# A change to a kernel

A Trainium2 kernel in raw Bass. Each change is traced through the code before it is run; then its result is given, and at the end why.

## The inputs

From the reference program:

~~~python
D_MODEL = 1024
BATCH = 1
SEQ = 512
DEPTH = 2
MIX_WIDTH = D_MODEL
PLE_DIM = 256
QBLOCK = 128
EPS = 1e-6
W_A = MIX_WIDTH // 4
POOL_WINDOWS = (2, 4, 8, 16)
N_POOL_GROUPS = 4
POOL_GC = W_A // N_POOL_GROUPS
W_B = MIX_WIDTH - W_A
DV_B = 128
H_B = W_B // DV_B
DK_B = DV_B // 2
B_ROT = DK_B // 4
ROPE_THETA = 500000.0
W_C = MIX_WIDTH // 2
DV_C = 128
H_C = W_C // DV_C
D_NOPE = 128
D_ROPE = 64
DQK_C = D_NOPE + D_ROPE
Q_LORA = 256
KV_LORA = 128
MLA_THETA = 10000.0
W_D = MIX_WIDTH - W_C
DK_D = 128
DV_D = 128
H_D = W_D // DV_D
CONV_K = 4
CHUNK = 64
CONV_CH = H_D * (2 * DK_D + DV_D)
EVEN_WIDTHS = (W_A, W_A, 2 * H_B * DK_B, 2 * H_B * DK_B, H_B * DV_B, W_B)
ODD_WIDTHS = (Q_LORA, KV_LORA, D_ROPE, W_C, CONV_CH, H_D, H_D, W_D)
N_MIXERS = 2
N_META = 16
BLOCK = 128
NEG_INF = -1e30
FOX_HEADS = 16
FOX_HEAD_DIM = D_MODEL // FOX_HEADS
FOX_IN = 3 * D_MODEL + FOX_HEADS
FOX_FORGET_BIAS = 2.0
HG_HEADS = 8
HG_KEY_DIM = 128
HG_VAL_DIM = D_MODEL // HG_HEADS
TOP_K = 2
def setup_inputs(seed=0):
    out = dict(first_inputs(seed))
    for name, value in second_inputs(seed + 1).items():
        if name != "x":
            out[name + "_2"] = value
    return out
def setup_inputs(seed=0):
    import zlib
    import numpy as np
    out = dict(_drawn_inputs(seed))
    spreads = {}
    factors = {'ev_pool_scale': 7.374,
     'ev_q_norm': 5.483,
     'ev_k_norm': 5.06,
     'ev_subln': 4.211,
     'od_q_a_norm': 8.0,
     'od_kv_a_norm': 8.0,
     'od_q_norm': 8.0,
     'od_k_norm': 8.0,
     'od_a_log': 2.766,
     'od_o_norm': 7.001,
     'meta_tokens_2': 3.446,
     'fox_norm_2': 6.846,
     'fox_b_f_2': 4.09,
     'fox_q_norm_2': 6.543,
     'fox_k_norm_2': 8.0,
     'hg_norm_2': 5.93,
     'hg_b_f_2': 29.049,
     'hg_lb_logits_2': 4.099,
     'hg_o_norm_2': 8.0,
     'moe_norm_2': 3.715,
     'moe_b_grp_2': 8.0,
     'moe_b_rt_2': 5.928}
    for name, (base, spread) in spreads.items():
        noise = np.random.default_rng([zlib.crc32(name.encode()), seed]).standard_normal(out[name].shape)
        drawn = base * np.exp(spread * noise) if base else spread * noise
        out[name] = jnp.asarray(drawn.astype(out[name].dtype))
    for name, factor in factors.items():
        out[name] = (out[name] * factor).astype(out[name].dtype)
    return out
~~~

## The kernel

This version passes the check below. Parts that the changes do not touch are left out, as marked.

~~~python
import math
import concourse.bass as bass
import numpy as np
from concourse import mybir
from collections import namedtuple
from contextlib import ExitStack
F32 = mybir.dt.float32
I32 = mybir.dt.int32
ALU = mybir.AluOpType
ACT = mybir.ActivationFunctionType
AX = mybir.AxisListType
P = 128
D = 1024
KD = D // P
SEQ, META = 512, 16
# ... lines 16 to 19 left out
XT = [1, 2, 3, 4]
# ... lines 21 to 25 left out
DQK = DNOPE + DROPE
HD = 4
FH, FD = 16, 64
HG = 8
NEXP, GROUPS, EPG, DFF = 32, 4, 8, 512
ROWS = 64
# ... lines 32 to 34 left out
def host_constants():
# ... lines 36 to 46 left out
    pairs = lambda b: (j[:, None] // (2 * b) == j[None, :] // (2 * b)) & (j[:, None] // b % 2 == 0) & (j[None, :] // b % 2 == 1)
# ... lines 48 to 57 left out
    c["steps"] = np.tile(ROWS * np.arange(1, 9, dtype=np.float64), (P, 1))
# ... lines 59 to 63 left out
    at, out = {}, []
    n = 0
    for k, v in c.items():
        at[k] = (n, v.shape[1])
# ... lines 68 to 73 left out
    def up(self, step=1):
        self.count += step
        return self.sem, step
    def at(self, n):
        return self.sem, self.base + n
    def last(self):
        return self.at(self.count)
class Program:
# ... lines 82 to 86 left out
        self.hT = sb("hidden_T", [P, KD, TOKENS])
# ... lines 88 to 94 left out
        self.arena = sb("arena", [P, self.arena_cols])
        self.psum = ctx.enter_context(nc.psum_tensor("psum", [P, 8, 512], F32))
        self.top = 0
        self.stop = 0
        self.chunks, self.slots, self.turns, self.earlier = [], [], [], []
# ... lines 100 to 106 left out
    def sig(self, *names):
        out = []
        for n in names:
            if n not in self.signals:
                self.signals[n] = Signal(self.sem(n))
            s = self.signals[n]
            s.base += s.count
            s.count = 0
            out.append(s)
        return out if len(out) > 1 else out[0]
# ... lines 117 to 119 left out
    def gain(self, n):
        return self.gains[:, n * KD:(n + 1) * KD]
    def take(self, *shape):
        n = int(np.prod(shape))
        ap = self.arena[:, self.top:self.top + n]
        self.top += n
        assert self.top <= self.arena_cols, (self.top, self.arena_cols)
        if len(shape) == 2:
            ap = ap.rearrange("p (a b) -> p a b", a=shape[0])
        if len(shape) == 3:
            ap = ap.rearrange("p (a b c) -> p a b c", a=shape[0], b=shape[1])
        return ap
# ... lines 132 to 134 left out
        earlier = [i for i in range(n) if self.slots[i] == slot]
# ... lines 136 to 143 left out
    def weights(self, n):
        _, k, w = self.chunks[n]
        return self.ring[:, self.slots[n], 0:k * w].rearrange("p (k w) -> p k w", k=k)
    def weights_wait(self, pe, n):
        pe.wait_ge(self.ring_in[self.slots[n]], 16 * self.turns[n])
    def chunk_used(self, n, signal):
        self.used[n] = (signal.sem, signal.base + signal.count)
    def feed(self, sp, upto):
        upto = min(upto, len(self.chunks))
        while self.fed < upto:
            n = self.fed
            src, k, w = self.chunks[n]
            if self.earlier[n] is not None:
                sp.wait_ge(*self.used[self.earlier[n]])
            at = 0
            for part in src if isinstance(src, list) else [src]:
                cols = part.shape[-1]
                sp.dma_start(self.weights(n)[:, :, at:at + cols], part.rearrange("(k p) w -> p k w", p=P)).then_inc(self.ring_in[self.slots[n]], 16)
                at += cols
            self.fed += 1
def row_of_all(ap1d, n):
    return ap1d.rearrange("(a n) -> a n", a=1).to_broadcast([P, n])
def stage_load_norm(g, gain, ring_upto):
# ... lines 167 to 181 left out
    sq, rows = g.take(2, D), g.take(4, D)
# ... lines 183 to 271 left out
    g.top = mark
# ... lines 273 to 275 left out
    rows = g.a["y_rows"][(NEXP - 2) * ROWS:].rearrange("(p n) (two c) -> p (n two) c", p=P, c=512)
    sp.dma_start(rows, zeros.to_broadcast([P, (OVER + 2) * ROWS // P * 2, 512])).then_inc(*g.y_rows_zeroed.up(16))
def zero_result_rows(g, sp):
    rows = g.a["y_rows"][0:(NEXP - 2) * ROWS].rearrange("(p n) c -> p (n c)", p=P).rearrange("p (m c) -> p m c", c=384)
# ... lines 280 to 282 left out
def inverse_root(g, pool, out, sums, scale, chain, done, times=None):
# ... lines 284 to 294 left out
        last = nc.tensor.matmul(out, l, r, start=i == 0, stop=i == len(left) - 1)
# ... lines 296 to 299 left out
    for _ in range(times):
# ... lines 301 to 319 left out
def stage_out(g, tiles, chunks, ring_upto, src=None, scratch=None, ahead=None):
# ... lines 321 to 326 left out
    grid = lambda ap, a: ap.rearrange("p (a b) -> p a b", a=a)
    flat_T, flat_S, flat_first, flat_few = scratch or (g.take(4 * 2048), g.take(8 * 512), g.take(1024), g.take(512 if leading else 0))
    T = [grid(flat_T[:, 2048 * n:2048 * n + 2048], 4) for n in range(4)]
    S = [[grid(flat_S[:, 512 * (4 * p + n):512 * (4 * p + n) + 512], 4) for n in range(4)] for p in range(2)]
    first = grid(flat_first, 2)
    if leading:
        few, part = grid(flat_few[:, 0:256], KD), grid(flat_few[:, 256:512], 2)
    pairs = [(1, 2), (3, 4)]
    rows = [row_blocks(src, pair) for pair in pairs]
    cols = weight_blocks(g, chunks)
    bank = lambda n: g.psum[:, n, :]
# ... lines 338 to 340 left out
    at = {job: i + 1 for i, job in enumerate(order)}
# ... lines 342 to 346 left out
    with nc.Block() as block:
        @block.tensor
        def _(pe):
# ... lines 350 to 369 left out
            def few_rows(half):
                pe.wait_ge(*padded.at(2))
                few_rows_by_weights(nc, bank(4 + 3 * half)[:, 0:P], few, g.weights(chunks[half])).then_inc(*gathered.up())
# ... lines 373 to 377 left out
            g.weights_wait(pe, chunks[0])
# ... lines 379 to 382 left out
            g.weights_wait(pe, chunks[1])
# ... lines 384 to 402 left out
        def _(pool):
            if leading:
                nc.gpsimd.memset(few[:, :, META:], 0.0).then_inc(*padded.up())
                nc.gpsimd.tensor_copy(few[:, :, 0:META], g.hT[:, :, 0:META]).then_inc(*padded.up())
            for p in range(2):
                pool.wait_ge(*copied.at(p + 1))
                for i, half in ((0, 1), (1, 0), (1, 1)):
                    dst = out(p, i, half)
                    nc.gpsimd.tensor_tensor(dst, dst, first[:, p, :], ALU.add).then_inc(*shared.up())
        @block.scalar
        def _(act):
# ... lines 414 to 416 left out
            for p in range(2):
                act.wait_ge(*ready.at(at[1, p]))
                nc.scalar.activation(first[:, p, :], A(p), ACT.Copy).then_inc(*copied.up())
# ... lines 420 to 422 left out
        def _(dve):
# ... lines 424 to 451 left out
            def take(n, p):
                i, half = {2: (0, 0), 6: (0, 1), 5: (1, 1), 7: (1, 1), 3: (0, 1), 4: (1, 0)}[n]
                dve.wait_ge(*ready.at(at[n, p]))
                if n in (6, 4, 5):
                    dve.wait_ge(*shared.at(3 * p + {6: 1, 4: 2, 5: 3}[n]))
                if n == 3:
                    dve.wait_ge(*added.at(taken_at[6, p]))
                if n == 7:
                    dve.wait_ge(*added.at(taken_at[5, p]))
                dst = out(p, i, half)
                nc.vector.tensor_tensor(dst, dst, where[n](p), ALU.add).then_inc(*added.up())
            g.weights_wait(dve, chunks[0])
            g.weights_wait(dve, chunks[1])
# ... lines 465 to 468 left out
            if leading:
                for half in range(2):
                    dve.wait_ge(*gathered.at(3 + half))
                    dst = g.h[0:META, 0, 512 * half:512 * half + 512]
                    nc.vector.tensor_tensor(dst, dst, g.psum[0:META, 4 + 3 * half, :], ALU.add).then_inc(*led.up())
# ... lines 474 to 503 stand in the diff
    taken_at = {job: i + 1 for i, job in enumerate(takes)}
    sums = [(0, 0), (0, 1), (0, 2), (0, 3), (1, 0), (1, 1), (1, 2), (1, 3)]
    complete = {1: 4, 2: 5, 3: 7, 4: 8}
    with nc.Block() as block:
        @block.tensor
        def _(pe):
            def turn(kind, t):
                n = TILES[t][1]
                if kind == "norm":
                    pe.wait_ge(*scaled.at(nth[t] + 1))
                for half in range(2):
# ... lines 515 to 517 left out
                    for c in range(4 * half, 4 * half + 4):
                        src = rows[0:n, nth[t] % 2, c * P:(c + 1) * P] if kind == "norm" else g.h[0:n, t, c * P:(c + 1) * P]
                        last = nc.tensor.transpose(g.psum[:, 6 + half, (c % 4) * P:(c % 4) * P + n], src, g.c("identity")[0:n, 0:n])
                    last.then_inc(*transposed.up())
            def product(n, p):
                if n == 1:
                    pe.wait_ge(*moved.at(2 * turn_at["raw", pairs[p][0]] + 1))
                if n == 2:
                    pe.wait_ge(*moved.at(2 * turn_at["raw", pairs[p][0]] + 2))
# ... lines 527 to 550 left out
            def project(e):
                p, _, i, half = blocks[e]
                a = TILES[pairs[p][i]][0] - META
                if e >= 2:
                    pe.wait_ge(*multiplied.at(e - 1))
                w = g.weights(proj_chunk)
                products(nc, bank(4 + e % 2), [pT[:, k, a:a + P] for k in range(2)], [w[:, k, 512 * half:512 * half + 512] for k in range(2)]).then_inc(*proj_ready.up())
            for s in steps:
                if s == steps[-1]:
                    pe.wait_ge(*multiplied.at(len(blocks) - 1))
                    hold(g, bank(4 + len(blocks) % 2), 4)
                if s[0] == "turn":
                    turn(*s[1:])
                elif s[0] == "proj":
                    if s[1] == 0:
                        g.weights_wait(pe, proj_chunk)
                        pe.wait_ge(*p_in.at(16))
                    project(s[1])
                else:
                    if s == (1, 0):
                        g.weights_wait(pe, chunks[0])
                    product(*s)
                    if s == (4, 0):
# ... lines 574 to 583 stand in the diff
            def copy(p):
                act.wait_ge(*ready.at(at[1, p]))
                nc.scalar.activation(first[:, p, :], bank(p), ACT.Copy).then_inc(*copied.up())
            def sigmoid(e):
                p, n, i, half = blocks[e]
                if n == 2:
                    act.wait_ge(*ready.at(at[2, p]))
                    nc.scalar.activation(gates[:, e, :], bank(p), ACT.Sigmoid).then_inc(*gated.up())
                else:
                    act.wait_ge(*taken.at(taken_at[n, p]))
                    nc.scalar.activation(gates[:, e, :], gates[:, e, :], ACT.Sigmoid).then_inc(*gated.up())
            def square(t):
# ... lines 596 to 600 left out
                nc.scalar.activation(sq[0:n, :], g.h[0:n, t, :], ACT.Square, accum_out=ss[0:n, nth[t]:nth[t] + 1]).then_inc(*squared.up())
            def scale(t):
                n = TILES[t][1]
                act.wait_ge(*rooted.at(nth[t] + 1))
                if nth[t] >= 2:
                    act.wait_ge(*transposed.at(2 * turn_at["norm", (few + list(XT))[nth[t] - 2]] + 2))
                nc.scalar.activation(rows[0:n, nth[t] % 2, :], g.h[0:n, t, :], ACT.Copy, scale=rs[0:n, nth[t]:nth[t] + 1]).then_inc(*scaled.up())
            for t in few:
                square(t)
# ... lines 610 to 625 left out
            square(4)
            scale(4)
        @block.vector
        def _(dve):
            def move(kind, t):
                a, n = TILES[t]
                for half in range(2):
                    dve.wait_ge(*transposed.at(2 * turn_at[kind, t] + half + 1))
                    src = bank(6 + half).rearrange("p (c n) -> p c n", c=4)[:, :, 0:n]
                    dst = g.hT[:, 4 * half:4 * half + 4, a:a + n]
                    if kind == "norm":
                        nc.vector.tensor_tensor(dst, src, gain[:, 4 * half:4 * half + 4].unsqueeze(2).to_broadcast([P, 4, n]), ALU.mult).then_inc(*moved.up())
                    else:
                        nc.vector.tensor_copy(dst, src).then_inc(*moved.up())
            def row_sum(p, i):
                (a11, a12), (a21, a22) = row_blocks(g.hT, pairs[p])
                s = S[p]
                if i == 0:
                    dve.wait_ge(*moved.at(2 * turn_at["raw", pairs[p][1]] + 2))
# ... lines 645 to 648 left out
            def take(n, p):
                dve.wait_ge(*ready.at(at[n, p]))
                dve.wait_ge(*copied.at(p + 1))
                dst = value(p, {6: 3, 5: 7}.get(n, n))
                if n in (7, 3):
                    dve.wait_ge(*taken.at(taken_at[{7: 5, 3: 6}[n], p]))
# ... lines 655 to 662 stand in the diff
            row_sum(0, 1)
            move("raw", 3)
            move("raw", 4)
# ... lines 666 to 668 left out
            for t in few:
                move("norm", t)
            multiply(1)
            for p in range(2):
                for n in (6, 5, 7, 3, 4):
# ... lines 674 to 682 stand in the diff
        @block.gpsimd
        def _(pool):
            def root(t):
                n, i = TILES[t][1], nth[t]
                pool.wait_ge(*squared.at(i + 1))
                inverse_root(g, pool, rs[0:n, i:i + 1], ss[0:n, i:i + 1], 1.0 / D, chain, rooted)
            def add(e):
                p, _, i, half = blocks[e]
                pool.wait_ge(*multiplied.at(e + 1))
                dst = g.h[:, pairs[p][i], 512 * half:512 * half + 512]
                nc.gpsimd.tensor_tensor(dst, dst, gates[:, e, :], ALU.add).then_inc(*added.up())
# ... lines 694 to 698 left out
            g.weights_wait(pool, chunks[0])
            g.weights_wait(pool, chunks[1])
# ... lines 701 to 715 left out
    g.top = mark
def stage_even_in(g, chunks, ring_upto):
# ... lines 718 to 725 left out
    g.pooling = pooling = Pooling(g)
# ... lines 727 to 731 left out
    gain = g.take(2, 64)
    sq, qn = g.take(2, 384), g.take(2, 384)
# ... lines 734 to 737 left out
    S = [[g.take(4, P) for _ in range(4)] for _ in range(2)]
    rows = [row_blocks(g.hT, pair) for pair in PAIRS]
# ... lines 740 to 743 left out
    bank = lambda n: g.psum[:, n, 0:384]
# ... lines 745 to 762 left out
        r, half = C[n]
# ... lines 764 to 774 left out
    with nc.Block() as block:
# ... lines 776 to 873 left out
        def _(act):
            def square(i):
# ... lines 876 to 983 left out
            def take(m, n, p):
                dst = value(m, {6: 3, 5: 7}.get(n, n), p)
                dve.wait_ge(*ready.at(made_at[m, n, p]))
                dve.wait_ge(*copied.at(copied_at(m, p)))
                if n in (7, 3):
                    dve.wait_ge(*taken.at(taken_at(m, {7: 5, 3: 6}[n], p)))
                v.tensor_tensor(dst, dst, where[n](p), ALU.add).then_inc(*taken.up())
# ... lines 991 to 1071 left out
        def _(pool):
# ... lines 1073 to 1100 left out
            pooling.windows(pool)
    g.top = mark
def rotate(g, pool, x1, x2, cos, sin, tmp, groups, half, gchain, done):
# ... lines 1104 to 1106 left out
    if done.count:
        pool.wait_ge(*done.last())
# ... lines 1109 to 1115 left out
    op(x2, t[2], t[3], ALU.add).then_inc(*done.up())
class Pooling:
    def __init__(self, g):
        self.g = g
        self.loaded, self.zeroed, self.pooled, self.mixed, self.chain, self.done = g.sig(
            "pool_weights_loaded", "padding_zeroed", "pooled", "pool_product_ready", "gpsimd_step", "pool_gated")
# ... lines 1122 to 1127 stand in the diff
        sp.dma_start(self.scale, a["ev_pool_scale"].rearrange("a (n p) -> p (a n)", p=P), allow_slow_non_contiguous=True).then_inc(*self.loaded.up(16))
        first, width = self.g.const_at["pool"]
        sp.dma_start(self.factors, a["constants"][:, first:first + width].rearrange("p (n t) -> p n t", n=2)).then_inc(*self.loaded.up(16))
# ... lines 1131 to 1165 left out
            products(self.g.nc, self.g.psum[:, 5 + 2 * n, :], [self.wp[:, n, :]], [self.s[:, n, 0, 16:]]).then_inc(*self.mixed.up())
    def gate(self, dve):
        g = self.g
# ... lines 1169 to 1175 stand in the diff
    scored, peaked, expd, inverted, combined, turned, placed, mixed, taken, squared, rooted, rows_ready, rows_turned, rows_placed, chain, gchain, gated = g.sig(
# ... lines 1177 to 1182 stand in the diff
    free = pooling.factors.rearrange("p a n -> p (a n)")
    o, osq = [g.take(WB), free[:, 2 * DVB:2 * DVB + WB]], free[:, 0:2 * DVB].rearrange("p (a n) -> p a n", a=2)
    so = g.take(2, HB)
    jobs = [(t, h) for t in range(4) for h in range(HB)]
    N = len(jobs)
# ... lines 1188 to 1193 stand in the diff
            def scores(j):
                t, h = jobs[j]
# ... lines 1196 to 1208 left out
            def values(j):
                t, h = jobs[j]
                pe.wait_ge(*placed.at(j + 1))
                if j >= 2:
                    pe.wait_ge(*taken.at(j - 1))
                products(nc, mix_slot(j), [aT[:, j % 2, k * P:(k + 1) * P] for k in range(t + 1)], [g.e_v[:, k, h * DVB:(h + 1) * DVB] for k in range(t + 1)]).then_inc(*mixed.up())
            def turn_rows(t, half):
                pe.wait_ge(*rows_ready.at(t + 1))
                if 2 * t + half > 0:
                    pe.wait_ge(*rows_placed.at(2 * t + half))
# ... lines 1219 to 1228 stand in the diff
                    turn(j - 3)
                if 4 <= j < N + 4:
                    if j == 4:
                        pe.wait_ge(*pooling.done.at(2))
                    values(j - 4)
                if j >= 14 and (j - 14) % HB in (0, 2):
# ... lines 1235 to 1242 stand in the diff
            for j in range(N + 6):
                if j < N:
                    t, h = jobs[j]
# ... lines 1246 to 1249 left out
                if 1 <= j < N + 1:
                    second = sc[:, (j - 1) % 4, 1, 0:cw(jobs[j - 1][0])]
                    act.wait_ge(*inverted.at(j))
                    nc.scalar.activation(second, second, ACT.Copy, scale=coef[:, (j - 1) % 4:(j - 1) % 4 + 1]).then_inc(*weighted.up())
# ... lines 1254 to 1268 left out
        def _(pool):
            for t in range(4):
                gate = hv(g.e_bg[:, t, :])
                nc.gpsimd.tensor_tensor(gate, gate, subln.unsqueeze(1).to_broadcast([P, HB, DVB]), ALU.mult).then_inc(*gated.up())
# ... lines 1273 to 1285 left out
        def _(dve):
# ... lines 1287 to 1300 left out
            def take(j):
                t, h = jobs[j]
                dve.wait_ge(*mixed.at(j + 1))
                if h == 0 and t >= 2:
                    dve.wait_ge(*rows_turned.at(2 * (t - 1)))
                v.tensor_scalar(o[t % 2][:, h * DVB:(h + 1) * DVB], mix_slot(j), inv[:, j % 6, 0:1], None, ALU.mult).then_inc(*taken.up())
# ... lines 1307 to 1310 left out
                dve.wait_ge(*chain.last())
                dve.wait_ge(*gated.at(t + 1))
                v.tensor_tensor(r, r, g.e_bg[:, t, :], ALU.mult).then_inc(*rows_ready.up())
# ... lines 1314 to 1323 stand in the diff
                    take(j - 5)
                if j >= 13 and (j - 13) % HB == 0 and j < N + 10:
                    finish_rows((j - 13) // HB)
                if j >= 15 and (j - 15) % HB in (0, 2):
                    place_rows((j - 15) // HB, (j - 15) % HB // 2)
    g.top = mark
def plan_odd(g):
    w = g.a["od_w_in"][0]
    chunks = [g.plan([w[:, 0:448], w[:, 2496:2504]], KD, 456)]
    chunks += [g.plan(w[:, 960 + 512 * n:1472 + 512 * n], KD, 512) for n in range(3)]
    chunks += [g.plan(w[:, 448:960], KD, 512), g.plan(w[:, 2504:3016], KD, 512)]
    up = [g.plan(g.a["od_w_uq"][0], 2, HC * DQK), g.plan(g.a["od_w_ukv"][0], 1, 1024)]
    out = [g.plan(g.a["od_w_out"][0][:, 512 * n:512 * n + 512], KD, 512) for n in range(2)]
    return chunks, up, out
def odd_layer(g, plans):
    chunks, up, out = plans
    g.top = 0
# ... lines 1341 to 1351 left out
    g.top = keep
    stage_delta(g, chunks[5], up[0], out[0] + 4)
    g.top = 0
    stage_out(g, XT, out, out[1] + 4)
def stage_odd_in(g, chunks, ring_upto):
# ... lines 1357 to 1366 left out
    sq = g.take(2, SEQ)
# ... lines 1368 to 1373 left out
    junk, low = g.take(4, 384), g.take(4, 384)
# ... lines 1375 to 1381 left out
    S = [[g.take(4, P) for _ in range(4)] for _ in range(2)]
# ... lines 1383 to 1392 left out
        r, half = C[n]
# ... lines 1394 to 1401 left out
    with nc.Block() as block:
        @block.tensor
        def _(pe):
# ... lines 1405 to 1411 left out
            def block_product(n, i):
                if n == 1:
                    if i % 2 == 0:
                        g.weights_wait(pe, chunks[1 + i // 2])
# ... lines 1416 to 1554 left out
        def _(pool):
# ... lines 1556 to 1570 left out
            pairs = low_ss.rearrange("p (t n) -> p n t", n=2)
# ... lines 1572 to 1594 left out
        def _(dve):
            v = nc.vector
            fl = lambda n: tmp[:, n, :].rearrange("p (t h) -> p t h", t=4)
            def gates(f):
# ... lines 1599 to 1624 left out
            def take(n, i):
                dst = spot({6: 3, 5: 7}.get(n, n), i)
                dve.wait_ge(*made.at(made_at[n, i]))
                dve.wait_ge(*copied.at(3 * i + 3))
                if n in (7, 3):
                    dve.wait_ge(*taken.at(taken_at({7: 5, 3: 6}[n], i)))
                v.tensor_tensor(dst, dst, where(n, i), ALU.add).then_inc(*taken.up())
# ... lines 1632 to 1684 left out
    g.top = mark
def stage_mla(g, up, gates, ring_upto):
# ... lines 1687 to 1696 left out
    scored, peaked, expd, map_turned, map_placed, mixed, rows_turned, rows_placed, inverted, taken, padded = g.sig(
        "scores_ready", "row_peaks", "probabilities", "maps_transposed", "first_map_placed",
        "mixed_ready", "rows_transposed", "rows_placed", "totals_inverted", "mixed_taken", "padding_zeroed")
    gain = [g.small[:, 320:512], g.take(DQK)]
# ... lines 1701 to 1703 left out
    sq = g.take(2, 2, DQK)
# ... lines 1705 to 1711 left out
    pT = g.o_low.rearrange("p t n -> p (t n)")[:, 0:1024].rearrange("p (a n) -> p a n", a=2)
# ... lines 1713 to 1716 left out
    pieces = {i: range(2 * i, 2 * i + 2) if i < 8 else range(3 * i - 8, 3 * i - 5) for i in range(12)}
    pieces[12], pieces[13] = range(28, 30), range(30, 32)
# ... lines 1719 to 1725 left out
    with nc.Block() as block:
# ... lines 1727 to 1853 left out
        def _(act):
            def square(i):
# ... lines 1856 to 1954 left out
            def take(j):
                t, h = jobs[j]
                dve.wait_ge(*mixed.at(j + 1))
                if h == 0 and t >= 2:
                    dve.wait_ge(*rows_turned.at(t - 1))
                w = total[:, j % 4:j % 4 + 1]
                v.reciprocal(w, w).then_inc(*inverted.up())
                dve.wait_ge(*inverted.last())
                v.scalar_tensor_tensor(o[:, t % 2, h * P:(h + 1) * P], value_bank(j), w, g.o_cgate[:, t, h * P:(h + 1) * P], ALU.mult, ALU.mult).then_inc(*taken.up())
# ... lines 1964 to 2014 left out
    g.top = mark
def stage_delta(g, gate_chunk, low_chunk, ring_upto):
# ... lines 2017 to 2027 left out
    mixed, started, outs, squared, rooted, normed, rows_turned, rows_placed = g.sig(
# ... lines 2029 to 2039 left out
    S, r, vn = (cut(shared, 512 * n, HD, P) for n in range(3))
# ... lines 2041 to 2052 left out
    blocks = lambda n, w: g.psum[:, n, 0:8 * w].rearrange("p (q w) -> p q w", q=8)
    eight = lambda x: slice(8 * x, 8 * x + 8)
    rows = lambda i: slice(32 * i, 32 * i + 32)
    bc = lambda ap: ap.unsqueeze(2).to_broadcast([P, HD, P])
    bank = lambda x, n: 2 * x + (n + 1) % 2
    other = lambda x, n: 2 * x + n % 2
    nth = lambda x, n: 2 * (n - 1) + x + 1
    half = lambda n, x: 2 * n + x + 1
# ... lines 2061 to 2064 left out
    with nc.Block() as block:
        @block.tensor
        def _(pe):
# ... lines 2068 to 2085 left out
            def first(x):
# ... lines 2087 to 2156 left out
            def update(n, x):
                if n == 0:
                    pe.wait_ge(*gate_out.at(3 + x))
                pe.wait_ge(*news.at(half(n, x)))
                for h in (2 * x, 2 * x + 1):
                    last = mm(H4(g.psum[:, 4 + x, :])[:, h % 2, :], kd[:, n, h, :], vn[:, h, :], start=True, stop=True)
                last.then_inc(*upds.up())
# ... lines 2164 to 2330 left out
        def _(pool):
# ... lines 2332 to 2363 left out
            for n in range(NCH):
                gate = H4(g.o_dgate[:, n, :])
# ... lines 2366 to 2372 left out
        def _(dve):
# ... lines 2374 to 2385 left out
            def first(x):
# ... lines 2387 to 2472 left out
    g.top = mark
# ... lines 2474 to 2476 left out
    chunks = [g.plan(w[:, 512 * n:512 * n + 512], KD, 512) for n in range(6)]
# ... lines 2478 to 2480 left out
    forget, chunks, out = plans
    g.top = 0
# ... lines 2483 to 2487 left out
def stage_fox_in(g, forget, chunks, ring_upto):
# ... lines 2489 to 2492 left out
    logits, gate, achain, cum_ready, cum_stored, padded, scaled_gain = g.sig(
# ... lines 2494 to 2499 left out
    gain = g.take(2, FD)
    sq, qn = g.take(2, 512), g.take(2, 512)
# ... lines 2502 to 2510 left out
    S = [spare[0:4], [ap[:, 0:512].rearrange("p (k n) -> p k n", k=4) for ap in (xs, ys, os)] + [spare[4]]]
    rows = [[[g.hT[:, 4 * k:4 * k + 4, P * t:P * t + P] for k in range(2)] for t in pair] for pair in PAIRS]
# ... lines 2513 to 2516 left out
    bank = lambda n: g.psum[:, n, :]
# ... lines 2518 to 2537 left out
        r, half = C[n]
# ... lines 2539 to 2546 left out
        r, half = (4, p) if n == "few" else C[n]
# ... lines 2548 to 2791 left out
            def take(m, n, p):
                dst = value(m, {6: 3, 5: 7}.get(n, n), p)
                dve.wait_ge(*ready.at(made_at[m, n, p]))
                dve.wait_ge(*copied.at(copied_at(m, p)))
                if n in (7, 3):
                    dve.wait_ge(*taken.at(taken_at(m, {7: 5, 3: 6}[n], p)))
                v.tensor_tensor(dst, dst, where[n](p), ALU.add).then_inc(*taken.up())
# ... lines 2799 to 2886 left out
    g.top = mark
# ... lines 2888 to 2905 left out
    sc, pT = g.take(4, 2, SEQ), g.take(2, 2, SEQ)
# ... lines 2907 to 3105 left out
    g.top = mark
# ... lines 3107 to 3110 left out
        self.layer = layer
        self.second = b
        self.up = [a, b, two_slots(0), two_slots(2)] if layer else [two_slots(0), a, b, two_slots(2)]
# ... lines 3114 to 3124 left out
        for half in range(2):
# ... lines 3126 to 3145 left out
        self.layer, self.a = layer, g.a
        self.w = g.take(KD, GROUPS + NEXP)
        self.bias = g.take(GROUPS + NEXP)
        self.gain = g.expert_gains[:, layer]
# ... lines 3150 to 3159 left out
        g.top = 0
        self.layer, self.tiles = layer, XT if layer else ALLT
# ... lines 3162 to 3168 left out
        self.weights = ExpertWeights(g, layer)
        self.router = Router(g, layer)
        self.top = g.top
# ... lines 3172 to 3177 left out
        self.scratch = block_sums, row_sums, first, rest[1]
# ... lines 3179 to 3183 left out
        g.top = self.top
        weights, tiles, places = self.weights, self.tiles, (self.gw, self.dest, self.slot, self.over)
# ... lines 3186 to 3188 left out
        g.top = 0
Route = namedtuple("Route", "sync tensor scalar gpsimd vector gates overflow overflow_slots rows_written fetched_rows used_rows rows_used")
def stage_route(g, tiles, keep, router, weights, gw, dest, slot, over, fetches):
# ... lines 3192 to 3201 left out
    gain = router.gain.rearrange("p k j -> p (k j)")
# ... lines 3203 to 3288 left out
        nc.tensor.matmul(C_by_expert, g.c("before"), by_expert, start=True, stop=False)
# ... lines 3290 to 3300 left out
        def take(side):
            act.wait_ge(*ready.at(T - 1 + side))
            cols, src = sides[side]
            nc.scalar.activation(turned_logits[part[1], cols, :], src[part[1], :, :], ACT.Copy).then_inc(*taken_a.up())
# ... lines 3305 to 3352 left out
        def take(side):
            dve.wait_ge(*ready.at(T - 1 + side))
            cols, src = sides[side]
            dve.wait_ge(*blank.at(2))
            v.tensor_copy(turned_logits[part[0], cols, :], src[part[0], :, :]).then_inc(*taken_v.up())
# ... lines 3358 to 3378 left out
        grid = lambda ap: ap.rearrange("p t (g e) -> p t g e", g=GROUPS)
# ... lines 3380 to 3412 left out
    def gates(dve):
# ... lines 3414 to 3425 left out
        v.tensor_tensor(bg, cnt.unsqueeze(2).to_broadcast([P, NEXP, 8]), g.c("steps").unsqueeze(1).to_broadcast([P, NEXP, 8]), ALU.is_gt).then_inc(*chain.up())
# ... lines 3427 to 3469 left out
def stage_experts(g, layer, tiles, keep, gw, dest, slot, over, weights, gains, route, finish, fetches):
# ... lines 3471 to 3485 left out
    gain = gains.rearrange("p k j -> p (k j)")
    up, down = weights.up, weights.down
# ... lines 3488 to 3509 left out
        return nc.vector.tensor_tensor(slot[:, :, 0:T], slot[:, :, 0:T], g.c("steps")[:, n:n + 1].unsqueeze(2).to_broadcast([P, 2, T]), ALU.subtract)
# ... lines 3511 to 3546 left out
        both = [m[:, :, ROWS * n:ROWS * n + ROWS].unsqueeze(2).to_broadcast([P, T, 2, ROWS]) for m in (match0, match1)]
# ... lines 3548 to 3558 left out
        _, t, k = jobs[n]
# ... lines 3560 to 3567 left out
    done, ma, oh, up_l, down_l, tu, rp, ur, si, ga, hT_, ps, pr, tv = g.over_sems
# ... lines 3569 to 3581 left out
    with nc.Block() as block:
# ... lines 3583 to 3616 left out
        def _(pe):
# ... lines 3618 to 3638 left out
            def fetching_pair(i):
                p, first, second = 3 * i + 1, 2, 3
# ... lines 3641 to 3664 left out
            def last_pair():
                p = PAIRS - 1
                first, second = NEXP - 2, NEXP - 1
# ... lines 3668 to 3939 left out
    for sig in (onehot, stepped, *turned, *placed):
        sig.count = PAIRS
    for b in range(3):
        for sig in up_in[b]:
            sig.count = 16 * len(range(b, NEXP, 3))
    for sig in dn_in:
        sig.count = 16 * PAIRS
# ... lines 3947 to 3949 left out
    for sig in (up_ready, hid, silu, h_turned, h_placed, dn_ready, y_placed):
        sig.count = NEXP
    g.top = mark
# ... lines 3953 to 3958 left out
def finish_norm(g, tiles, gain, ring_upto, weights):
# ... lines 3960 to 3964 left out
    rows = flat[:, 0:2 * D].rearrange("p (a n) -> p a n", a=2)
    sq = flat[:, 2 * D:3 * D]
    ss, rs = flat[:, 3 * D:3 * D + 5], flat[:, 3 * D + 8:3 * D + 13]
    def feed(sp, sems, up_ready, slots):
        if slots == 2:
            sp.wait_ge(sems[5], 16 * g.gathers)
            sp.wait_ge(up_ready.sem, up_ready.base + NEXP - 1)
        while g.fed < ring_upto and g.slots[g.fed] < slots:
            g.feed(sp, g.fed + 1)
# ... lines 3974 to 3986 left out
    def scalar(act):
        def square(i):
# ... lines 3989 to 4023 left out
def finish_store(g, tiles):
    added, stored = g.sig("residual_added", "output_stored")
    out = g.a["out"].rearrange("b (t p) d -> p (b t) d", p=P)
    def feed(sp, sems, up_ready, slots):
        pass
# ... lines 4029 to 4043 left out
def plan_hg(g):
    w = g.a["hg_w_in_2"][0]
    first = len(g.chunks) % 4
    column = {"q": 0, "f": D, "v": 2 * D, "g": 3 * D}
    chunks = {}
    for kind, half, slot in (("q", 0, 0), ("q", 1, 1), ("f", 0, 2), ("f", 1, 3), ("v", 0, 0), ("g", 0, 1), ("v", 1, 0), ("g", 1, 1)):
        a = column[kind] + 512 * half
        chunks[kind, half] = g.plan(w[:, a:a + 512], KD, 512, (first + slot) % 4)
# ... lines 4052 to 4055 left out
    chunks, out = plans
    g.top = 0
# ... lines 4058 to 4061 left out
def stage_hg(g, chunks, out):
    nc = g.nc
    ready, freed, vfreed, loaded, bound, exps, sig, kept, logs, chain, cumd = g.sig(
        "product_ready", "bank_read_by_scalar", "bank_read_by_vector", "layer_vectors_loaded", "exp_inputs", "gate_exps", "forget_sigmoids", "keys_ready",
        "log_gates", "vector_step", "gates_cumulated")
    padded, parted, turned, few_in = g.sig("padding_zeroed", "parts_placed", "heads_transposed", "few_values_loaded")
    subbed, exped, used, producted, maskd, summed, blocks, assembled = g.sig(
# ... lines 4069 to 4080 left out
    A, kT, on, S, kTm, osq = cut(s3, 0, 2, SEQ), cut(s3, 1024, 2, SEQ), cut(s3, 2048, 2, SEQ), cut(s3, 3072, 2, P), cut(s3, 3328, 2, P), cut(s3, 3584, 4, P)
# ... lines 4082 to 4086 left out
    gain = g.small[:, 498:499]
    first_decay = g.small[:, 512:640].rearrange("p (h t) -> p h t", h=HG)
    masks = g.c("masks").rearrange("p (e t) -> p e t", e=6)
    bank = lambda n: g.psum[:, n, :]
# ... lines 4091 to 4095 left out
    first = g_v[:, 4, 0:768].rearrange("p (a n) -> p a n", a=3)
# ... lines 4097 to 4126 left out
    pieces = {}
    for it, more in dense.items():
        pieces[it] = [(len(units) + i, k) for i in range(len(more)) for k in range(KD)]
# ... lines 4130 to 4155 left out
    with nc.Block() as block:
# ... lines 4157 to 4369 left out
        def _(act):
# ... lines 4371 to 4418 left out
            def square(h):
# ... lines 4420 to 4499 left out
        def _(dve):
# ... lines 4501 to 4527 left out
            def mask(h):
# ... lines 4529 to 4531 left out
                grid = lambda ap: ap.rearrange("p (e c t) -> p e c t", e=6, c=4)
# ... lines 4533 to 4552 left out
            def gate(h):
# ... lines 4554 to 4577 left out
            def take(n, i):
                r, half = {6: (0, 1), 5: (1, 1), 7: (1, 1), 3: (0, 1), 4: (1, 0)}[n]
                dst = spot(i, r, half)
                dve.wait_ge(*made.at(made_at[n, i]))
                dve.wait_ge(*copied.at(i + 1))
                if n in (7, 3):
                    dve.wait_ge(*taken.at(taken_at({7: 5, 3: 6}[n], i)))
                v.tensor_tensor(dst, dst if n in (7, 3) else first[:, i % 3, :], where(n, i), ALU.add).then_inc(*taken.up())
# ... lines 4586 to 4632 left out
            for it in range(ITS):
                for s in range(8):
                    if (it, s) == (0, 5):
                        dve.wait_ge(*cumd.at(8))
                        v.tensor_tensor(first_decay, g_b[:, :, META - 1:META].to_broadcast([P, HG, META]), g_b[:, :, 0:META], ALU.subtract).then_inc(*kept.up())
# ... lines 4638 to 4646 left out
                    if s == 1 and it >= 3:
                        gate(it - 3)
# ... lines 4649 to 4654 left out
                    for u in ends.get(8 * it + s - 1, []):
                        if by_vector(u):
                            evict(u)
def plan_first_half(g):
    a = g.a
    even = [g.plan(a["ev_w_in"][0][:, 0:512], KD, 512)] + [g.plan(a["ev_w_in"][0][:, 512 + 384 * n:896 + 384 * n], KD, 384) for n in range(8)]
    even_out = [g.plan(a["ev_w_out"][0][:, 512 * n:512 * n + 512], KD, 512) for n in range(2)]
    return even, even_out
def plan_ple(g, layer):
    proj = g.plan(g.a["ple_w_proj"][layer], 2, D)
    return [g.plan(g.a["ple_w_gate"][layer][:, 512 * n:512 * n + 512], KD, 512) for n in range(2)], proj
def build(nc, a, const_at):
    with ExitStack() as ctx:
        g = Program(nc, ctx, a, const_at)
        plans = {}
        plans["even"] = plan_first_half(g)
        plans["ple0"] = plan_ple(g, 0)
        plans["odd"] = plan_odd(g)
        plans["ple1"] = plan_ple(g, 1)
        plans["fox"] = plan_fox(g)
        plans["hg"] = plan_hg(g)
# ... lines 4676 to 4686 stand in the diff
        experts = fox_layer(g, plans["fox"])
        experts.run(g, plans["hg"][0]["f", 1] + 1)
        experts = hg_layer(g, plans["hg"])
# ... lines 4690 to 4696 left out
def kernel(**inputs):
# ... lines 4698 to 4702 left out
    at, constants = host_constants()
    laid = {name: _np.ascontiguousarray(inputs[name]) for name in _INS}
    laid["p_T"] = _np.ascontiguousarray(_np.transpose(_np.asarray(inputs["p"])[:, 0], (0, 2, 1)))
    laid["od_conv_T"] = _np.ascontiguousarray(_np.transpose(_np.asarray(inputs["od_conv_w"])[0], (1, 0)))
    laid["ev_pool_w"] = _np.ascontiguousarray(_np.asarray(inputs["ev_pool_w"])[0])
    norms = _np.concatenate([_np.asarray(inputs[n]).reshape(-1, D) for n in ("norm_g", "fox_norm_2", "hg_norm_2", "moe_norm_2")])
# ... lines 4709 to 4713 left out
    args["out"] = nc.dram_tensor("out_0", (1, SEQ, D), F32, kind="ExternalOutput").ap()
    args["x_rows"] = nc.dram_tensor("expert_rows_in", (SLOTS, D), F32).ap()
# ... lines 4716 to 4720 left out
~~~

## The check

Each version is built for the chip and then run in the instruction-level simulator with its race detector on. The run must end, and the outputs must be finite and agree with the reference within bounds. A version can fail by a data race, a semaphore race, a deadlock, NaN or inf, wrong values, a read of memory that it has not written, or a refusal by the build. The simulator fills memory that was never written with NaN and refuses most reads of bytes that still belong to an earlier tile.

## Change 1, to the kernel above

~~~diff
--- before.py
+++ after.py
@@ -474,30 +474,40 @@
             for n, p in takes[2:]:
                 take(n, p)
     g.top = mark
-def stage_ple(g, layer, chunks, proj_chunk, tiles, gain, ring_upto):
+PAIRS_OF_TILES = [(1, 2), (3, 4)]
+PLE_BLOCKS = [(0, 2, 0, 0), (1, 2, 0, 0), (0, 7, 1, 1), (0, 3, 0, 1), (0, 4, 1, 0), (1, 7, 1, 1), (1, 3, 0, 1), (1, 4, 1, 0)]
+Parked = namedtuple("Parked", "proj square out_scratch low high")
+def stage_ple(g, layer, chunks, proj_chunk, tiles, gain, ring_upto, parked=None):
     nc = g.nc
     mark = g.top
     p_in, ready, gated, multiplied, added, proj_ready = g.sig("inputs_loaded", "product_ready", "gate_ready", "gate_applied", "residual_added", "gate_product_ready")
     squared, rooted, scaled, transposed, moved, chain = g.sig("rows_squared", "norm_ready", "rows_scaled", "rows_transposed", "transposed_moved", "gpsimd_step")
     copied, taken, summed, weighted = g.sig("values_copied", "bank_read_by_vector", "block_sums_ready", "weight_sums_ready")
-    pT = g.take(2, SEQ)
+    pT = None if parked else g.take(2, SEQ)
+    if parked:
+        g.top = parked.low
     T = [g.take(4, 512) for _ in range(4)]
     S = [[g.take(4, P) for _ in range(4)] for _ in range(2)]
+    if parked:
+        g.top = parked.high
     first, gates = g.take(2, 512), g.take(8, 512)
-    sq, rows = g.take(D), g.take(2, D)
+    sq, rows = parked.square if parked else g.take(D), g.take(2, D)
     ss, rs = g.take(5), g.take(5)
     few = [0] if 0 in tiles else []
-    pairs = [(1, 2), (3, 4)]
+    pairs = PAIRS_OF_TILES
     operands = [block_products(row_blocks(g.hT, pair), weight_blocks(g, chunks), S[p], T) for p, pair in enumerate(pairs)]
     bank = lambda n: g.psum[:, n, :]
     where = lambda n, p: bank(p) if n < 3 else bank(2) if n in (4, 6, 7) else bank(3)
     steps = [("turn", "raw", 1), ("turn", "raw", 2), (1, 0), ("turn", "raw", 3), (2, 0), ("turn", "raw", 4), ("proj", 0), (1, 1), (2, 1)]
     steps += [("turn", "norm", t) for t in few] + [("proj", 1), (6, 0), (5, 0), (7, 0), ("proj", 2), (3, 0), ("proj", 3), (4, 0), ("proj", 4)]
     steps += [(6, 1), (5, 1), ("turn", "norm", 1), (7, 1), ("proj", 5), ("turn", "norm", 2), (3, 1), ("proj", 6), (4, 1), ("proj", 7), ("turn", "norm", 3), ("turn", "norm", 4)]
+    if parked:
+        steps = [("turn", "raw", 1), ("turn", "raw", 2), (1, 0), ("turn", "raw", 3), (2, 0), ("turn", "raw", 4), (1, 1), (6, 0), (2, 1), (5, 0), (7, 0), (3, 0), (4, 0)]
+        steps += [(6, 1), (5, 1), (7, 1), ("turn", "norm", 1), (3, 1), (4, 1), ("turn", "norm", 2), ("turn", "norm", 3), ("turn", "norm", 4)]
     at = {job: i + 1 for i, job in enumerate(s for s in steps if s[0] in range(1, 8))}
     turn_at = {s[1:]: i for i, s in enumerate(s for s in steps if s[0] == "turn")}
     nth = {t: i for i, t in enumerate(few + list(XT))}
-    blocks = [(0, 2, 0, 0), (1, 2, 0, 0), (0, 7, 1, 1), (0, 3, 0, 1), (0, 4, 1, 0), (1, 7, 1, 1), (1, 3, 0, 1), (1, 4, 1, 0)]
+    blocks = PLE_BLOCKS
     block_at = {block[:2]: e for e, block in enumerate(blocks)}
     value = lambda p, n: gates[:, block_at[p, n], :]
     takes = [(n, p) for p in range(2) for n in (6, 5, 7, 3, 4)]
@@ -574,10 +584,12 @@
                         g.chunk_used(chunks[0], ready)
                     if s == (3, 1):
                         g.chunk_used(chunks[1], ready)
-            g.chunk_used(proj_chunk, proj_ready)
+            if not parked:
+                g.chunk_used(proj_chunk, proj_ready)
         @block.sync
         def _(sp):
-            sp.dma_start(pT, g.a["p_T"][layer].rearrange("(k p) t -> p k t", p=P)).then_inc(*p_in.up(16))
+            if not parked:
+                sp.dma_start(pT, g.a["p_T"][layer].rearrange("(k p) t -> p k t", p=P)).then_inc(*p_in.up(16))
             g.feed(sp, ring_upto)
         @block.scalar
         def _(act):
@@ -655,8 +667,9 @@
                 nc.vector.tensor_tensor(dst, dst if n in (7, 3) else first[:, p, :], where(n, p), ALU.add).then_inc(*taken.up())
             def multiply(e):
                 dve.wait_ge(*gated.at(e + 1))
-                dve.wait_ge(*proj_ready.at(e + 1))
-                nc.vector.tensor_tensor(gates[:, e, :], gates[:, e, :], bank(4 + e % 2), ALU.mult).then_inc(*multiplied.up())
+                if not parked:
+                    dve.wait_ge(*proj_ready.at(e + 1))
+                nc.vector.tensor_tensor(gates[:, e, :], gates[:, e, :], parked.proj[e] if parked else bank(4 + e % 2), ALU.mult).then_inc(*multiplied.up())
             move("raw", 1)
             move("raw", 2)
             row_sum(0, 0)
@@ -674,9 +687,9 @@
                     take(n, p)
                     if n in (7, 3, 4):
                         multiply(block_at[p, n])
-                    if p and n == 5:
+                    if p and n == (7 if parked else 5):
                         move("norm", 1)
-                    if p and n == 7:
+                    if p and n == (4 if parked else 7):
                         move("norm", 2)
             move("norm", 3)
             move("norm", 4)
@@ -1122,6 +1135,7 @@
         self.wp = g.take(2, P)
         self.scale = g.take(2)
         self.s = g.take(2, 2, 16 + SEQ)
+        self.end = g.top
         self.factors = g.take(2, SEQ)
     def load(self, sp):
         a = self.g.a
@@ -1169,7 +1183,14 @@
         for n in range(2):
             dve.wait_ge(*self.mixed.at(n + 1))
             g.nc.vector.scalar_tensor_tensor(g.hT[:, n, META:], g.psum[:, 5 + 2 * n, :], self.scale[:, n:n + 1], g.e_gate[:, n, :], ALU.mult, ALU.mult).then_inc(*self.done.up())
-def stage_even_attention(g, ring_upto):
+def park_products(g):
+    low, high = 2 * (16 + SEQ) + 2 * SEQ, g.pooling.end
+    first, second = g.arena[:, 0:4 * 512], g.pooling.s.rearrange("p a b n -> p (a b n)")
+    grid = lambda ap, e: ap[:, 512 * e:512 * e + 512]
+    proj = [grid(first, e) for e in range(4)] + [grid(second, e) for e in range(4)]
+    scratch = (g.arena[:, low:low + 8192], g.arena[:, low + 8192:low + 12288], g.arena[:, high:high + 1024], None)
+    return Parked(proj, g.arena[:, 0:D], scratch, low, high)
+def stage_even_attention(g, ring_upto, proj_chunk, parked):
     nc = g.nc
     mark = g.top
     pooling, lam, subln = g.pooling, g.e_lam, g.e_subln
@@ -1177,6 +1198,7 @@
         "scores_ready", "row_peaks", "exponentials", "totals_inverted", "maps_combined", "heads_transposed", "heads_placed", "mixed_ready", "mixed_taken",
         "heads_squared", "norm_ready", "rows_scaled", "rows_transposed", "rows_placed", "vector_step", "gpsimd_step", "gates_scaled")
     weighted = g.sig("values_copied")
+    p_in, proj_ready, proj_taken = g.sig("inputs_loaded", "product_ready", "bank_read_by_vector")
     strip = g.small[:, 512:1024]
     peak, total, inv, coef = g.take(4, 2), g.take(4, 2), g.take(6, 2), g.take(4)
     sc, aT = g.take(4, 2, SEQ), g.take(2, SEQ)
@@ -1188,6 +1210,10 @@
     cw = lambda t: P * (t + 1)
     hv = lambda a: a.rearrange("p (h d) -> p h d", h=HB)
     mix_slot = lambda j: g.psum[:, 5 + j % 2, 0:P]
+    input_block = lambda t, k: g.hT[:, 2 + (2 * t + k) % 6, META + P * (3 - (2 * t + k) // 6):META + P * (4 - (2 * t + k) // 6)]
+    proj_order = [5, 7, 0, 1, 2, 3, 4, 6]
+    pieces = {4: [(0, 0)], 5: [(0, 1)], 24: [(6, 0)], 25: [(6, 1)], 30: [(7, 0)], 31: [(7, 1)]}
+    pieces.update({j: [(q, 0), (q, 1)] for q, j in ((1, 7), (2, 9), (3, 11), (4, 13), (5, 18))})
     with nc.Block() as block:
         @block.tensor
         def _(pe):
@@ -1219,10 +1245,25 @@
                 for c in range(3):
                     last = nc.tensor.transpose(g.psum[:, 7, c * P:(c + 1) * P], o[t % 2][:, (3 * half + c) * P:(3 * half + c + 1) * P], g.c("identity"))
                 last.then_inc(*rows_turned.up())
+            def project(q, k):
+                p, _, i, half = PLE_BLOCKS[proj_order[q]]
+                if (q, k) == (0, 0):
+                    g.weights_wait(pe, proj_chunk)
+                    pe.wait_ge(*p_in.at(64))
+                    pe.wait_ge(*pooling.done.at(2))
+                if q and k == 0:
+                    pe.wait_ge(*proj_taken.at(q))
+                if q > 4 and k == 0:
+                    pe.wait_ge(*rows_placed.at(2 * (q - 4)))
+                last = nc.tensor.matmul(g.psum[:, 7, :], input_block(PAIRS_OF_TILES[p][i] - 1, k), g.weights(proj_chunk)[:, k, 512 * half:512 * half + 512], start=k == 0, stop=k == 1)
+                if k:
+                    last.then_inc(*proj_ready.up())
             pooling.products(pe)
             for j in range(N + 11):
                 if j < N:
                     scores(j)
+                for q, k in pieces.get(j, []):
+                    project(q, k)
                 if j == 3:
                     hold(g, g.psum[:, 7, :], 2)
                 if 3 <= j < N + 3:
@@ -1235,8 +1276,13 @@
                     if j == N + 8:
                         hold(g, g.psum[:, 0, :], 4)
                     turn_rows((j - 14) // HB, (j - 14) % HB // 2)
+            g.chunk_used(proj_chunk, proj_ready)
         @block.sync
         def _(sp):
+            g.feed(sp, proj_chunk + 1)
+            for t in range(4):
+                at = 2 + 2 * t % 6
+                sp.dma_start(g.hT[:, at:at + 2, META + P * (3 - 2 * t // 6):META + P * (4 - 2 * t // 6)], g.a["p_T"][0][:, P * t:P * t + P].rearrange("(k p) t -> p k t", p=P)).then_inc(*p_in.up(16))
             g.feed(sp, ring_upto)
         @block.scalar
         def _(act):
@@ -1314,10 +1360,16 @@
             def place_rows(t, half):
                 dve.wait_ge(*rows_turned.at(2 * t + half + 1))
                 v.tensor_copy(g.hT[:, 2 + 3 * half:5 + 3 * half, META + t * P:META + (t + 1) * P], g.psum[:, 7, 0:384].rearrange("p (c n) -> p c n", c=3)).then_inc(*rows_placed.up())
+            def park(q):
+                dve.wait_ge(*proj_ready.at(q + 1))
+                v.tensor_copy(parked.proj[proj_order[q]], g.psum[:, 7, :]).then_inc(*proj_taken.up())
             pooling.gate(dve)
             for j in range(N + 12):
                 if j < N:
                     peaks(j)
+                for q, k in pieces.get(j - 1, []):
+                    if k:
+                        park(q)
                 if 1 <= j < N + 1:
                     invert(j - 1)
                 if 5 <= j < N + 5:
@@ -4676,11 +4728,11 @@
         even, even_out = plans["even"]
         stage_load_norm(g, g.gain(0), even[3])
         stage_even_in(g, even, even_out[0] + 2)
-        stage_even_attention(g, even_out[0] + 4)
-        g.top = 0
-        stage_out(g, XT, even_out, even_out[1] + 4)
+        parked = park_products(g)
         gate, proj = plans["ple0"]
-        stage_ple(g, 0, gate, proj, XT, g.gain(1), plans["odd"][0][0] + 4)
+        stage_even_attention(g, even_out[0] + 4, proj, parked)
+        stage_out(g, XT, even_out, even_out[1] + 4, None, parked.out_scratch)
+        stage_ple(g, 0, gate, proj, XT, g.gain(1), plans["odd"][0][0] + 4, parked)
         odd_layer(g, plans["odd"])
         gate, proj = plans["ple1"]
         stage_ple(g, 1, gate, proj, ALLT, g.gain(2), plans["fox"][0] + 4)
~~~

### Trace

1. The diff, hunk by hunk.
- `stage_ple` gains `parked`: with it there is no `pT`, T and S start at `low`, `first` and `gates` start at `high`, `sq` comes from `parked.square`, and `steps` has no "proj".
- Parked `stage_ple` drops the `p_in` DMA, the `proj_ready` wait and its `chunk_used`. `multiply` reads `parked.proj[e]`. `move("norm", 1)` and `move("norm", 2)` come later.
- `Pooling` records `end` before `factors`.
- `park_products` defines eight 512-column places (four at arena 0, four over `pooling.s`) and the scratch for `stage_out`.
- `stage_even_attention` gains signals `p_in`, `proj_ready`, `proj_taken` and a schedule `pieces`. PE gets `project` into PSUM bank 7, SP gets four DMAs into `g.hT`, and DVE gets `park` out of bank 7.
- `build` passes the new arguments and no longer resets `g.top` between stages.

2. Parked `stage_ple` order. PE turns norm 1 after (7, 1) and norm 2 after (4, 1). DVE moves norm 1 after take 7 of pair 1 and norm 2 after take 4. The turn order remains raw 1 to 4, then norm 1 to 4, and the DVE moves keep it. `project(s[1])` is never reached. The final hold waits `multiplied.at(7)`; multiply order on DVE is unchanged. No count is short here.

3. Inputs in `g.hT`. The DMA for t has `at = 2 + 2 * t % 6`, so 2, 4, 6, 2, at token tiles 3, 3, 3, 2. `input_block(t, k)` gives chunks 2,3 / 4,5 / 6,7 at tile 3, and for t=3 chunks 2,3 at tile 2. The two agree. Each DMA increments by 16, and `p_in.at(64)` needs all four in full, which is how the Trainium skill's DMA page says landing must be tested.

4. Could placed rows overwrite inputs still needed? `proj_order` gives t = 3, 3, 0, 2, 1, 0, 1, 2 for q = 0..7. The t=3 input lies in tile 2; q=0 and q=1 finish at PE j=7, and `place_rows(2, 0)` is at DVE j=27. The last reader of tile 3 is q=7 at PE j=31. `place_rows(3, 0)` at DVE j=33 waits for `rows_turned` 7, issued by PE after q=7. Matmuls complete in program order, so these reads are closed. `pooling.gate` writes chunks 0 and 1 only, apart from the DMAs.

5. Bank 7, writes by `project`. q=0 waits `pooling.done.at(2)`, so the gate's read of bank 7 is over. q=1 to 7 wait `proj_taken.at(q)`, which is the park of q-1. For the turned rows, N = 24 and `turn_rows` runs at PE j = 14, 16, 20, 22, 26, 28, 32, 34. q=5 at j=18 waits `rows_placed` 2, q=6 at j=24 waits 4, q=7 at j=30 waits 6. Each covers both transposed halves before it. A project never overwrites unread rows.

6. Bank 7, the opposite direction: does `turn_rows` wait until the product is parked? Its lines are `pe.wait_ge(*rows_ready.at(t + 1))` and, past the first, `pe.wait_ge(*rows_placed.at(2 * t + half))`. Neither names `proj_taken`. An order may still follow through DVE program order, if the `rows_ready` increment stands after `park` on DVE. Parks: `pieces.get(j - 1, [])` with k=1 puts q=4 at DVE j=14, q=5 at 19, q=6 at 26, q=7 at 32. `finish_rows(t)`, whose last operation increments `rows_ready`, runs at DVE j = 13, 19, 25, 31.

7. The middle case, t=1: DVE j=19 does `park(5)` first and `finish_rows(1)` later in the same trip. `rows_ready` 2 therefore implies that the park precedes it, and `turn_rows(1, 0)` at PE j=20 is ordered.

8. t=0: `finish_rows(0)` is in trip 13 and `park(4)` in trip 14. At PE j=14, `values(10)` waits `placed` 11. If that placement is made by ACT after its j=14 weighting, the wait `inverted.at(14)` reaches DVE's `invert(13)`, which follows `park(4)`. The placing lines are left out, so this case stays undecided.

9. t=3, the last trip: `finish_rows(3)` is in DVE trip 31 and `park(7)` in DVE trip 32. PE at j=31 issues `project(7, 1)`. At j=32 PE has no scores (j ≥ 24), no turn (j ≥ 27) and no values (j ≥ 28). It has `hold(g, g.psum[:, 0, :], 4)` on bank 0 and then `turn_rows(3, 0)`. That waits `rows_ready` 4, given in DVE trip 31, and `rows_placed` 6, given by `place_rows(2, 1)` in DVE trip 29. Both lie before `park(7)` in DVE's own order. The next `proj_taken` wait on PE would be for q=8, which does not exist.

10. So the transposes into `g.psum[:, 7, c * P:(c + 1) * P]` and the DVE copy `v.tensor_copy(parked.proj[proj_order[q]], g.psum[:, 7, :])` touch the same bank and bytes with nothing between them. `proj_ready` 8 orders the product before the park, but not the park before the transposes. The Trainium skill's PSUM page states that a TensorE write and a VectorE read on one bank and quadrant at once are a collision, and that the hardware does not arbitrate.

11. t=2 for comparison: `finish_rows(2)` is in DVE trip 25, `park(6)` in trip 26, `turn_rows(2, 0)` at PE j=26. The waits there that are visible are `rows_ready` 3, `rows_placed` 4 and `taken` 21, the last from DVE trip 25. ACT's weighting ended at its j=24, so the path suggested in step 8 is also absent. The same pair is open again.

12. Remaining places. `low` is 1056 + 1024 = 2080, and the four places at arena 0 end at 2048, below it. `pooling.s` holds 2·2·528 = 2112 columns, enough for 2048. `high = pooling.end` follows `s`, so the `gates` of `stage_ple` do not cover the places. `sq` is arena 0:1024, the places of e=0 and e=1; whether squares begin after those multiplies rests on left-out lines. `chunk_used(proj_chunk, proj_ready)` records count 8, after the last product. No cyclic wait appears: `park(q)` needs only PE's earlier trip, and `project` needs only DVE's earlier trips.

13. Ranking: the open pair of step 9 is in the wait structure itself, in the first attention stage, and does not depend on timing. A detector that follows semaphores should report bank 7 between `turn_rows` and `park` before any output is compared. A corrupted parked product would be only its consequence. The forecast is a data race.

Verdict before the run: it fails with a data race (chance of passing: 5 in 100).

### Result

The version failed with a data race.

~~~text
PsumBankConflict: PSUM bank conflict (core 0): PE WRITE(psum) and the earlier DVE READ(psum) both use PSUM bank 7, partitions 0-31, and nothing orders them: the earlier instruction is DVE instruction #260 and engine PE is only synchronized with DVE instructions through #255.
Prior Instruction I-2363 : DVE TensorCopy wait:S[product_ready]>=65 out=[dt.float32@arena_set+1024:[[24464, 128], [1, 512]]] in=[dt.float32@psum_set+3584:[[4096, 128], [1, 512]]]  update:S[bank_read_by_vector]++1
Current Instruction I-1617 :  PE Matmult wait:S[rows_scaled]>=5 out=[dt.float32@psum_set+3584:[[4096, 128], [1, 128]]] in=[dt.float32@constants_set:[[1933, 128], [1, 128]], dt.float32@arena_set+23046:[[24464, 128], [1, 128]]] start_tensor_calc=True stop_tensor_calc=True is_transpose=True tile_size=(128, 128) tile_position=(0, 0) 
~~~

## Trying a fix

The message pairs a DVE copy of bank 7 into `arena_set+1024`, 512 columns wide, with a PE transpose into bank 7. Column 1024 is place 2, and `proj_order[4]` is 2, so the copy is `park(4)`. The transpose waits `rows_scaled`>=5 and belongs to `turn_rows(0, 0)`, the case that step 8 left undecided; steps 9 to 11 found the same gap for t=3 and t=2. `finish_rows(0)` gives `rows_ready` in DVE trip 13 and `park(4)` follows in trip 14, so PE knows DVE only through #255 while the copy is #260. The change set this off by putting `project` into bank 7 without a `proj_taken` wait in `turn_rows`. The products issued before the turns of t number t + 5, so `proj_taken.at(t + 5)` in `turn_rows` closes all four cases.

~~~diff
--- before.py
+++ after.py
@@ -1241,4 +1241,5 @@
             def turn_rows(t, half):
                 pe.wait_ge(*rows_ready.at(t + 1))
+                pe.wait_ge(*proj_taken.at(t + 5))
                 if 2 * t + half > 0:
                     pe.wait_ge(*rows_placed.at(2 * t + half))
~~~

The counts 5, 6, 7 and 8 match the products issued before PE trips 14, 20, 26 and 32, so every transpose into bank 7 follows the latest park. No cycle shows: `park(4)` in DVE trip 14 needs `scores(14)`, which PE issues before the turn, and the other parks need only earlier PE trips. The remaining risk is a fault hidden behind this one, in the reused arena places or the reordered `stage_ple`, where left-out lines matter. Chance of passing: 83 in 100.

The patched version passed the check.

The run confirms that the added wait closes the order the message names, with no other fault or deadlock in the simulator; the patched version was not run on a chip. It cures the fault. At t=1 `rows_ready` already covered the park, and at half 1 the wait repeats that of half 0, so neither adds order. It gives up the unordered overlap of transposes with parks. No run tested the later pairs alone.

## Why change 1 failed

The Trainium skill's PSUM page gives the rule: a TensorE write and a VectorE read of one bank and quadrant must be ordered. Before the change, the `peaked` wait in `scores(2)` closed the gate's read of bank 7 ahead of the hold at PE j=3, and `rows_placed` closed each copy of turned rows before the next transposes. The printed lines show no other read of the bank between them. On a chip (not run) an overlap raises `PSUM_COLLISION` with bad reads; transposes that land before the copy leave wrong values in the parked product.

The trace in hindsight. The forecast was right. Steps 6, 9 and 10 decided it: `turn_rows` has no wait on `proj_taken`, and `rows_ready` can precede the park. One statement is false: step 11's list of visible waits leaves out `placed` 23, which the printed `values(22)` also waits for at PE j=26.

The trace proved the t=3 pair, but the message names the same fault at t=0, which step 8 left undecided because it rested on left-out lines. The result settles that doubt: no path through `placed` and `inverted` covers `park(4)`. Step 11 also leans on the unprinted waits of `turn(23)` and on the left-out lines that give `placed` 23, so t=2 is likely, and no run showed it. The t=3 pair was not reported by a run either.

The patched version waits for the park at every t. Its pass also shows that the `sq` doubt of step 12 raised no fault in the simulator.

To carry over. When a new product borrows a PSUM bank between existing uses, check both directions: the new write must be ordered after the old reader, and the next old write after the new reader, by a wait of its own or by one that already covers it. A ready signal from the reader's engine covers the second only if it is given after the new read.
